# A change to a kernel

A Trainium2 kernel in Tile for eight cores. Each change is traced through the code before it is run; then its result is given, and at the end why.

## The inputs

From the reference program:

~~~python
D_MODEL = 1024
BATCH = 1
SEQ = 2048
DEPTH = 1
N_MEM = 256
HEAD_DIM = 64
SB_HEADS = 6
DSA_HEADS = 6
MEM_HEADS = 4
SB_W = SB_HEADS * HEAD_DIM
DSA_W = DSA_HEADS * HEAD_DIM
MEM_W = MEM_HEADS * HEAD_DIM
MIX_W = SB_W + DSA_W + MEM_W
KV_RANK = 128
IDX_HEADS = 8
IDX_DIM = 32
TOPK_MAX = 256
N_BUCKETS = 32
MAX_DISTANCE = 128
BLOCK_Q = 128
RMS_EPS = 1e-6
IN_SPLITS = (SB_W, SB_W, SB_W, SB_W,
             DSA_W, KV_RANK, DSA_W, IDX_HEADS * IDX_DIM, IDX_DIM, IDX_HEADS,
             MEM_W, MEM_W)
IN_COLS = sum(IN_SPLITS)
kernel_name = "hymba_sb_dsa_mem_hybrid"
_drawn_inputs = setup_float32
def setup_float32(seed: int = 0) -> dict:
    key = jax.random.key(0)
    ks = jax.random.split(key, 12)
    f32 = jnp.float32
    x = jax.random.normal(ks[0], (BATCH, SEQ, D_MODEL), f32)
    mem = jax.random.normal(ks[1], (BATCH, N_MEM, D_MODEL), f32)
    pre_norm_g = 1.0 + 0.05 * jax.random.normal(ks[2], (DEPTH, D_MODEL), f32)
    post_norm_g = 1.0 + 0.05 * jax.random.normal(ks[3], (DEPTH, D_MODEL), f32)
    w_in = jax.random.normal(ks[4], (DEPTH, D_MODEL, IN_COLS), f32) * D_MODEL ** -0.5
    w_uk = jax.random.normal(ks[5], (DEPTH, KV_RANK, DSA_HEADS, HEAD_DIM), f32) * KV_RANK ** -0.5
    w_uv = jax.random.normal(ks[6], (DEPTH, KV_RANK, DSA_HEADS, HEAD_DIM), f32) * KV_RANK ** -0.5
    kv_norm_g = 1.0 + 0.05 * jax.random.normal(ks[7], (DEPTH, KV_RANK), f32)
    w_mem_kv = jax.random.normal(ks[8], (DEPTH, D_MODEL, 2 * MEM_W), f32) * D_MODEL ** -0.5
    w_out = jax.random.normal(ks[9], (DEPTH, MIX_W, D_MODEL), f32) * MIX_W ** -0.5
    rel_bias = 0.5 * jax.random.normal(ks[10], (N_BUCKETS, DSA_HEADS), f32)
    return {"x": x, "mem": mem, "pre_norm_g": pre_norm_g, "post_norm_g": post_norm_g,
            "w_in": w_in, "w_uk": w_uk, "w_uv": w_uv, "kv_norm_g": kv_norm_g,
            "w_mem_kv": w_mem_kv, "w_out": w_out, "rel_bias": rel_bias}
def setup_float32(seed=0):
    import zlib
    import numpy as np
    out = dict(_drawn_inputs(seed))
    spreads = {}
    factors = {'kv_norm_g': 4.053}
    for name, (base, spread) in spreads.items():
        noise = np.random.default_rng([zlib.crc32(name.encode()), seed]).standard_normal(out[name].shape)
        drawn = base * np.exp(spread * noise) if base else spread * noise
        out[name] = __import__('jax').numpy.asarray(drawn.astype(out[name].dtype))
    for name, factor in factors.items():
        out[name] = (out[name] * factor).astype(out[name].dtype)
    return out
def setup_inputs():
    return {k: jnp.asarray(v).astype(jnp.bfloat16) for k, v in setup_float32(0).items()}
~~~

## The kernel

This version passes the check below. Parts that the changes do not touch are left out, as marked.

~~~python
import contextlib
import math
import numpy as np
import ml_dtypes
import concourse.bass as bass
import concourse.tile as tile
from concourse.libnrt import PhysicalAddress, get_dma_mask_from_physical, logical_to_physical_core_id
from concourse import mybir
from concourse.bass_isa import ReduceOp
from concourse.alu_op_type import AluOpType as A
AF = mybir.ActivationFunctionType
F32 = mybir.dt.float32
BF = mybir.dt.bfloat16
FH = mybir.dt.float16
FR = mybir.dt.float32r
PSUM = bass.MemoryType.PSUM
DRAM = bass.MemoryType.DRAM
ET = mybir.EngineType
D = 1024
S = 2048
NQ = 256
HD = 64
EPS = 1e-6
TOPK = 256
N_COARSE = 7
N_FINE = 10
F0 = 8
AHEAD_CARRY = 2
C_SBQ, C_SBK, C_SBV, C_SBG = 0, 384, 768, 1152
C_DQ, C_CKV, C_DG, C_IQ, C_IK, C_IW, C_MQ, C_MG = 1536, 1920, 2048, 2432, 2688, 2720, 2728, 2984
NCOL = 3240
def input_shard_spec():
    return {"w_mem_kv": (None, None, ("core_a", "core_b", "hbm"))}
def _bucket(n):
    n = np.maximum(n, 0)
    nf = np.maximum(n, 1).astype(np.float32)
    large = 16 + (np.log(nf / np.float32(16)) / np.float32(math.log(8.0)) * np.float32(16)).astype(np.int32)
    return np.where(n < 16, n, np.minimum(large, 31))
# ... lines 39 to 41 left out
    ident = np.eye(128, dtype=np.float32)
# ... lines 43 to 68 left out
def kernel(tc, ins, outs):
# ... lines 70 to 77 left out
    noff = [0]
    nn = [256 - 16 * j for j in range(16)]
    for j in range(16):
        noff.append(noff[-1] + nn[j])
    NT = noff[16]
    pid = nc.sync.partition_id()
    evs = [0]
    def evac(out_, in_, scale=None):
        evs[0] += 1
        if evs[0] % 2:
            if scale is None:
                return nc.vector.tensor_copy(out_, in_)
            else:
                return nc.vector.tensor_scalar(out_, in_, scale, None, A.mult)
        else:
            return nc.scalar.activation(out_, in_, AF.Copy, scale=1.0 if scale is None else scale)
    def held(on, f, *args, **kw):
        one = f(*args, **kw)
        for o in on if isinstance(on, list) else [on]:
            tc.add_manual_dep(one.ins, o.ins.name, mybir.DependencyInfo(
                mybir.DependencyClass.Sync, mybir.DependencyReason.DATA), reason="held")
        return one
    stack = contextlib.ExitStack()
    with stack:
        per = stack.enter_context(tc.tile_pool(name="per", bufs=1))
        tmp = stack.enter_context(tc.tile_pool(name="tmp", bufs=2))
        rl = stack.enter_context(tc.tile_pool(name="rl", bufs=8))
        ov = stack.enter_context(tc.tile_pool(name="ov", bufs=1))
        ps = stack.enter_context(tc.tile_pool(name="ps", bufs=1, space=PSUM))
        def bank(shape, dt, nm, b):
            return ps.tile(shape, dt, name=nm, offset=2048 * b)
        MSG = 768 + 256 + 256 + 256 + 128
        com = per.tile([128, 336], BF, name="com")
        core = per.tile([128, 1056], BF, name="core")
        Qa = per.tile([128, 6, 256], BF, name="Qa")
        msgall = per.tile([128, 8, MSG], BF, name="msgall")
        qlat = per.tile([128, 6, 256], BF, name="qlat")
        mqT = per.tile([128, 2, 256], BF, name="mqT")
        gate = per.tile([128, 8, 256], BF, name="gate")
        mix = per.tile([128, 8, 256], BF, name="mix")
        iq4 = per.tile([128, 4, 8, 16], FR, name="iq4")
        identh = per.tile([128, 128], FH, name="identh")
        Wall = per.tile([128, 16, 32], FH, name="Wall")
        Dt = per.tile([128, 6, 32], BF, name="Dt")
        ones = per.tile([128, 128], BF, name="ones")
        selg = per.tile([128, 4], BF, name="selg")
        qlatF = per.tile([128, 6, 256], BF, name="qlatF")
        Ex = per.tile([128, 6, 32], BF, name="Ex")
        safe = per.tile([128, 8], F32, name="safe")
        flag = per.tile([128, 1], mybir.dt.int32, name="flag")
        zer = per.tile([128, 512], BF, name="zer")
        wuv = per.tile([128, 6, 64], BF, name="wuv")
        rstd = per.tile([128, 4], F32, name="rstd")
        mhalf = per.tile([128, 1], F32, name="mhalf")
        kvg = per.tile([128, 2], F32, name="kvg")
        hl = per.tile([128, 1], F32, name="hl")
        preg = per.tile([128, 8], BF, name="preg")
        pregf = per.tile([128, 8], F32, name="pregf")
        kvgb = per.tile([128, 1], BF, name="kvgb")
        rb = per.tile([32, 6], BF, name="rb")
        rb31 = per.tile([32, 6], BF, name="rb31")
        rbd = per.tile([32, 6], BF, name="rbd")
        ss = per.tile([128, 4], F32, name="ss")
        css = per.tile([128, 2], F32, name="css")
        am = per.tile([128, 8], F32, name="am")
        ident, tri, selc = com[:, 0:128], com[:, 128:256], com[:, 256:272]
        Mq, sbm, sb01 = core[:, 0:1024], core[:, 1024:1040], core[:, 1040:1056]
        ejb = com[:, 288:336]
        o_ = [0]
        def place(nbytes):
            a = o_[0]
            o_[0] += (nbytes + 31) // 32 * 32
            return a
        O_WQ = place(32768)
        O_WK = place(14336)
        O_WI = place(4736)
        O_XKT = place(4096)
        O_XQ = place(4096)
        O_MEM = place(4096)
        O_MT = place(4096)
        O_WM = place(2048)
        O_MSG = place(3328)
        O_KT = place(1536)
        O_IK = place(1024)
        place(256)
        O_XQT = place(4096)
        O_WU = place(4096)
        O_KE = place(12288)
        O_KO = place(12288)
        O_IKA = place(8192)
        O_S = place(12288)
        O_SB = place(6144)
        O_J = place(6144)
        def ovt(shape, dt, nm, off):
            return ov.tile(shape, dt, name=nm, offset=off)
# ... lines 173 to 187 left out
        KE = ovt([128, 3, 2048], BF, "KE", O_KE)
        KO = ovt([128, 3, 2048], BF, "KO", O_KO)
        ikall = ovt([128, 8, 256], FR, "ikall", O_IKA)
        xk = ovt([128, 2, 1024], BF, "xk", O_S)
        jks = [ovt([128, 1024], BF, f"jk{i}", O_J + 2048 + 2048 * i) for i in range(2)]
        xns = [ovt([128, 1024], FH, f"xn{i}", O_S + 8192 + 2048 * i) for i in range(2)]
        wxk = ovt([128, 8, 128], BF, "wxk", O_S + 4096)
        wxw = ovt([128, 8, 128], BF, "wxw", O_S + 6144)
        x2 = ins["x"][0]
        wi = ins["w_in"][0].rearrange("(k p) c -> p k c", p=128)
        nc.sync.dma_start(xk[:], x2[bass.ds(pid * 256, 256), :].rearrange("(a p) d -> p a d", p=128))
        nc.sync.dma_start(com[:], com_d[:, :])
        xs = x2.rearrange("(i e) d -> i e d", e=8)
        nc.sync.dma_start(xq[:], xs[:, bass.ds(pid, 1), :].rearrange("(a p) e d -> p a (e d)", p=128))
        nc.sync.dma_start(preg[:], ins["pre_norm_g"][0].rearrange("(k p) -> p k", p=128),
                          allow_slow_non_contiguous=True)
        nc.sync.dma_start(wi_[:], wi[:, :, C_IQ:C_MQ])
        nc.sync.dma_start(KE[64:96, 0, :], carry_d[:, :])
        nc.sync.dma_start(rb[:], ins["rel_bias"][:, :])
        nc.sync.dma_start(rb31[:], ins["rel_bias"][31:32, :].partition_broadcast(32))
        oh = ovt([32, 32 * 128], BF, "oh", O_SB)
        nc.sync.dma_start(oh[:], oh_d[bass.ds(pid, 1), :, :].rearrange("a p c -> p (a c)"))
        nc.sync.dma_start(wk[:, :, 0:384], wi[:, :, C_SBK:C_SBV])
        nc.sync.dma_start(wk[:, :, 384:768], wi[:, :, C_SBV:C_SBG])
        nc.sync.dma_start(wk[:, :, 768:896], wi[:, :, C_CKV:C_DG])
        nc.sync.dma_start(memx[:], ins["mem"][0].rearrange("(a p) d -> p a d", p=128))
        nc.sync.dma_start(wm[:, :, 0, :], ins["w_mem_kv"][0].rearrange("(k p) c -> p k c", p=128))
        nc.vector.memset(mhalf[:], -0.5)
        nc.vector.memset(ones[:], 1.0)
        nc.vector.memset(zer[:], 0.0)
        nc.vector.memset(selg[:], 0.0)
        nc.vector.memset(selg[:, 0:1], 1.0 / 45.0)
        nc.vector.memset(selg[0:64, 1:2], 1.0 / 16.0)
        nc.vector.memset(selg[64:128, 2:3], 1.0 / 16.0)
        nc.vector.memset(selg[0:64, 3:4], 1.0 / 400.0)
        nc.vector.tensor_copy(identh[:], ident)
        nc.vector.memset(Wall[:].rearrange("p g m -> p (g m)").bitcast(F32), 0.0)
        nc.vector.memset(Qa[:].rearrange("p h q -> p (h q)").bitcast(F32), 0.0)
        nc.vector.tensor_copy(hl[:], com[:, 272:273])
        nc.vector.tensor_copy(pregf[:], preg[:])
        lastn = [None, None]
        def normT(src, i0, xt):
            for a in range(2):
                jk = jks[a]
                nc.scalar.activation(jk[:], src[:, a, :], AF.Square, accum_out=ss[:, i0 + a:i0 + a + 1])
                ms = tmp.tile([128, 1], F32, tag="ms", name="ms")
                nc.vector.tensor_scalar(ms[:], ss[:, i0 + a:i0 + a + 1], 1.0 / D, EPS, A.mult, A.add)
                lastn[0] = nc.gpsimd.tensor_tensor(rstd[:, i0 + a:i0 + a + 1], ms[:], mhalf[:, 0:1], A.pow)
                xn = xns[a]
                nc.vector.tensor_scalar(xn[:], src[:, a, :], rstd[:, i0 + a:i0 + a + 1], None, A.mult)
                pt = bank([128, 8, 128], FH, "pt", 2 + a)
                for k in range(8):
                    nc.tensor.transpose(pt[:, k, :], xn[:, k * 128:(k + 1) * 128], identh[:])
                lastn[1] = nc.vector.tensor_tensor(
                    xt[:, :, a * 128:(a + 1) * 128], pt[:],
                    pregf[:].unsqueeze(2).broadcast_to([128, 8, 128]), A.mult)
        pai = [0]
        pai_n = [2]
        def pa(early=0):
            pai[0] += 1
            b = (pai[0] % 2 if pai_n[0] == 2 else pai[0] % 3, (0, 1, 4, 5, 6, 7)[pai[0] % 6])[early]
            return bank([128, 512], F32, f"pa{pai[0]}", b)
        def nb3():
            pai[0] += 1
            return pai[0] % pai_n[0]
        def projT(xt, lhs, outp):
            for k in range(8):
                nc.tensor.matmul(outp, lhs(k), xt[:, k, :], start=(k == 0), stop=(k == 7))
        normT(xk, 0, xkT)
        nc.gpsimd.tensor_copy(wxk[:].rearrange("p k (c d) -> p k c d", c=4),
                              wi_[:, :, 256:288].unsqueeze(2).broadcast_to([128, 8, 4, 32]))
        pk = pa(True)
        projT(xkT, lambda k: wxk[:, k, :], pk[:, 0:256])
# ... lines 261 to 310 left out
        with tc.collective(replica_groups=groups,
# ... lines 312 to 323 left out
            def pin(one):
                return tc.keep_in_program_order(one)
# ... lines 326 to 330 left out
            def f_v(a, half):
# ... lines 332 to 342 left out
                ms = tmp.tile([128, 1], F32, tag="ms", name="ms")
                nc.vector.tensor_scalar(ms[:], css[:, a:a + 1], 1.0 / 128, EPS, A.mult, A.add)
                rs = tmp.tile([128, 1], F32, tag="rs", name="rs")
                nc.gpsimd.tensor_tensor(rs[:], ms[:], mhalf[:, 0:1], A.pow)
                nc.vector.tensor_scalar(mC[:, a, :], pk[:, 384:512], rs[:], None, A.mult)
            def f_sbq(t):
                pk = pa()
                for k in range(8):
                    pin(nc.tensor.matmul(pk[:, 0:256], wq[:, k, 128 * t:128 * t + 128], xqT[:, k, :],
                                         start=(k == 0), stop=(k == 7)))
                nc.vector.tensor_scalar(Qa[0:64, 2 * t, :], pk[0:64, 0:256], 0.125, None, A.mult)
                nc.scalar.activation(Qa[64:128, 2 * t + 1, :], pk[64:128, 0:256], AF.Copy, scale=0.125)
            def f_mt(a):
                pt = bank([128, 8, 128], BF, f"ptm{a}", nb3())
                for k in range(8):
                    pin(nc.tensor.transpose(pt[:, k, :], memx[:, a, k * 128:(k + 1) * 128], ident))
                nc.scalar.activation(mT[:, :, a * 128:(a + 1) * 128], pt[:], AF.Copy)
            def f_ct():
                pt = bank([128, 8, 128], BF, "ptc", nb3())
                for a in range(2):
                    pin(nc.tensor.transpose(pt[:, a, :], mC[:, a, :], ident))
                nc.vector.tensor_copy(mCT, pt[:, 0:2, :].rearrange("p a c -> p (a c)"))
            nc.gpsimd.tensor_copy(wm[:, :, 1, :], wm[:, :, 0, :])
            def f_mk():
                pk = pa()
                for k in range(8):
                    pin(nc.tensor.matmul(pk[:, 0:256], wm[:, k, :, :].rearrange("p a c -> p (a c)"), mT[:, k, :],
                                         start=(k == 0), stop=(k == 7)))
                evac(mMT, pk[:, 0:256])
            def f_mn():
                pk = pa()
                for a in range(2):
                    for k in range(8):
                        pin(nc.tensor.matmul(pk[:, a * 64:a * 64 + 64], mT[:, k, a * 128:(a + 1) * 128],
                                             wm[:, k, 0, :], start=(k == 0), stop=(k == 7)))
                evac(msg[:, 1536:1664], pk[:, 0:128])
# ... lines 379 to 393 left out
            def dots(b):
                ci, qt, kc, gb, gs = b
                rts = []
                for g, r, lim in gs:
# ... lines 398 to 403 left out
                    rt = rl.tile([128, 512], FH, tag="rt", name="rt")
# ... lines 405 to 451 left out
            n3 = cc.remote_dma_broadcast_einops(msgall[:], msg[:], remote_sem=s3, repeat="R p k -> S p R k")
            cc.wait_inc(s3, n3, acquire=[msgall[:]])
        def KQ(h):
            return (KE if h % 2 == 0 else KO), h // 2, 64 * (h % 2)
        def Vk(j, c0, c1):
            return msgall[:, j // 2, (j % 2) * 384 + c0:(j % 2) * 384 + c1]
        with tc.issue_after(last_sev[0].ins):
# ... lines 459 to 461 left out
        sm = per.tile([128, 64], F32, name="sm")
        sc = iter(range(64))
        def col():
            i = next(sc)
            return sm[:, i:i + 1]
        L = [1024, 2048]
# ... lines 468 to 470 left out
        for q in range(2):
# ... lines 472 to 475 left out
            nc.vector.memset(midf[q], 1.02)
        def step(q, src, m, width, last):
            nc.vector.tensor_scalar(junk[q][:], src, m, 0.0, A.is_ge, A.add, accum_out=cnt[q])
            nc.vector.tensor_scalar(stp[q], cnt[q], float(TOPK), 1.0 if last else 0.5, A.is_ge, A.subtract)
            return nc.vector.scalar_tensor_tensor(m, stp[q], width, m, A.mult, A.add)
        wid = per.tile([128, 2, N_COARSE], F32, name="wid")
# ... lines 482 to 491 left out
        def sharpen(q):
            return nc.scalar.activation(sh_t[q][:], s_t[q][:], AF.Relu, scale=rhw[q], bias=nb[q])
        def fine(q, it):
            return step(q, sh_t[q][:], midf[q], 0.5 ** it, it == N_FINE - 1)
        def pin(one):
            return tc.keep_in_program_order(one)
        groups_j = [[j] for j in range(8)] + [[8, 9], [10, 11, 12], [13, 14, 15]]
        SP = ovt([128, 6, NT], BF, "SP", O_WK)
        last_sp = []
        fill = []
        def add_proj(c0, done):
            st = {}
            def one(k):
                if k == 0:
                    st["pk"] = pa()
                pin(nc.tensor.matmul(st["pk"][:, 0:256], wq[:, k, c0:c0 + 128], xqT[:, k, :],
                                     start=(k == 0), stop=(k == 7)))
                if k == 7:
                    done(st["pk"])
            for k in range(8):
                fill.append(lambda k=k: one(k))
        dqs = {}
        def dq_done(t):
            def done(pk):
                dqs[t] = tmp.tile([128, 256], BF, tag=f"dq{t}", name="dq")
                nc.scalar.activation(dqs[t][:], pk[:, 0:256], AF.Copy)
            return done
        def wuk_t():
            pt = bank([128, 8, 128], BF, "ptu", nb3())
            for t in range(3):
                pin(nc.tensor.transpose(pt[:, t, :], wuk[:, t * 128:(t + 1) * 128], ident))
            nc.scalar.activation(wukT[:], pt[:, 0:3, :], AF.Copy)
        def ql(t):
            for e in range(2):
                pq = pa()
                pin(nc.tensor.matmul(pq[:, 0:256], wukT[64 * e:64 * e + 64, t, :], dqs[t][64 * e:64 * e + 64, :],
                                     start=True, stop=True))
                nc.scalar.activation(qlat[:, 2 * t + e, :], pq[:, 0:256], AF.Copy, scale=kvg[:, 1:2])
        def mq_done(t):
            return lambda pk: nc.scalar.activation(mqT[:, t, :], pk[:, 0:256], AF.Copy, scale=0.125)
        def g_done(t):
            return lambda pk: nc.scalar.activation(gate[:, t, :], pk[:, 0:256], AF.Copy)
# ... lines 534 to 541 left out
        def gate_proj(t):
            c0 = 384 + 128 * t if t < 3 else (1152 + 128 * (t - 3) if t < 6 else 1792 + 128 * (t - 6))
            add_proj(c0, g_done(t))
# ... lines 545 to 548 left out
        def bound_squares():
            nc.gpsimd.tensor_tensor(sqs[:, 0:1536], qlat[:].rearrange("p h q -> p (h q)"),
                                    qlat[:].rearrange("p h q -> p (h q)"), A.mult)
            nc.gpsimd.tensor_tensor(sqs[:, 1536:2048], mqT[:].rearrange("p h q -> p (h q)"),
                                    mqT[:].rearrange("p h q -> p (h q)"), A.mult)
            nc.gpsimd.tensor_tensor(sqs[0:64, 2048:3072].rearrange("p (h m) -> p h m", h=4),
                                    msgall[0:64, 0:4, 1280:1536], msgall[0:64, 0:4, 1280:1536], A.mult)
        def bound_sums():
# ... lines 557 to 563 left out
            bj = tmp.tile([128, 28], F32, tag="bj", name="bj")
            with tc.issue_after(last_f0[0].ins):
                nc.vector.tensor_scalar(bj[:], pb[:, 0:28], 1.0, 0.0, A.is_gt, A.add, accum_out=safe[:, 1:2])
            bad = tmp.tile([128, 1], BF, tag="bad", name="bad")
            nc.vector.scalar_tensor_tensor(bad[:], safe[:, 0:1], 4.0, safe[:, 1:2], A.is_gt, A.add)
            pg_[1] = bad
        def bound_flags():
            pb = pg_[0]
            pin(nc.tensor.matmul(pb[:, 64:65], ones[:], pg_[1][:], start=True, stop=True))
            nc.vector.tensor_scalar(safe[:, 2:3], pb[:, 64:65], 0.5, None, A.is_lt)
            last_flag[0] = nc.vector.tensor_scalar(flag[:], pb[:, 64:65], 0.5, None, A.is_gt)
# ... lines 575 to 583 left out
        def carry_sums(j0, j1):
            for j in range(j0, j1):
                n, o = nn[j], noff[j]
                for h in range(6):
                    c, s_ = pos[h]
                    pin(nc.tensor.matmul(pcs[h % 2][32 * c:32 * c + 32, s_, 16 * j:256], ejb[:, 16 - j:48 - j],
                                         SP[:, h, o:o + n], start=(c not in started), stop=False,
                                         skip_group_check=True, tile_position=(0, 32 * c)))
                    started.add(c)
        last_sh = [None]
        sh_at = {17: 0, 20: 1}
        for grp in groups_j:
            o, w = noff[grp[0]], sum(nn[j] for j in grp)
            for t in range(3):
                pz = bank([128, 2, 256], F32, f"pza{u}", 4 + u % 4)
                u += 1
                for e in range(2):
                    h = 2 * t + e
                    K, tt, r = KQ(h)
                    for j in grp:
                        x = noff[j] - o
                        pin(nc.tensor.matmul(pz[:, e, x:x + nn[j]], K[:, tt, j * 128:(j + 1) * 128],
                                             Qa[:, h, 16 * j:256], start=(e == 0 and j == grp[0]), stop=(e == 1),
                                             skip_group_check=True))
                with tc.issue_after(last_sh[0].ins) if last_sh[0] else contextlib.nullcontext():
                    last_sp.append(nc.scalar.activation(SP[:, 2 * t:2 * t + 2, o:o + w], pz[:, :, 0:w], AF.Softplus))
                if u in sh_at:
                    with tc.issue_after(last_sp[-1].ins):
                        last_sh[0] = sharpen(sh_at[u])
                    if sh_at[u] == 0:
# ... lines 614 to 617 left out
                if u == 29:
                    carry_sums(5, 10)
                while fill and len(fill) > nfill * (total - u) // total:
                    fill.pop(0)()
            for j in grp:
                oj = noff[j]
                last_mul[0] = nc.gpsimd.tensor_tensor(SP[:, :, oj:oj + 16], SP[:, :, oj:oj + 16],
                                        sb01.unsqueeze(1).broadcast_to([128, 6, 16]), A.mult)
        tc_after = contextlib.ExitStack()
        for one in last_sp[-4:]:
            tc_after.enter_context(tc.issue_after(one.ins))
        with tc_after:
            while fill:
                fill.pop(0)()
            pm_ = ovt([128, 2, 4, 256], BF, "pm_", O_S)
            rl2 = ovt([128, 2, 256], F32, "rl2", O_S + 4096)
            def mem_logits(m):
                pl = bank([128, 4, 256], F32, f"plm{m}", 4 + 2 * m)
                for h in range(4):
                    r = 64 * (h % 2)
                    pin(nc.tensor.matmul(pl[:, 2 * (h % 2) + h // 2, :],
                                         msgall[r:r + 64, h, 1280 + m * 128:1280 + m * 128 + 128],
                                         mqT[r:r + 64, h // 2, :], start=True, stop=True, skip_group_check=True))
                return nc.scalar.activation(pm_[:, m, :, :], pl[:], AF.Exp, scale=safe[:, 2:3])
            po2c = ovt([128, 2, 256], F32, "po2c", O_S + 6144)
            def mem_values():
                po2 = bank([128, 2, 256], F32, "po2", 2)
                ls2 = bank([128, 2, 256], F32, "ls2", 3)
                sto = set()
                for m in range(2):
                    for h in range(4):
                        e = h % 2
                        vv = msgall[:, 4 + h, 1536 + m * 64:1536 + m * 64 + 64]
                        pin(nc.tensor.matmul(po2[64 * e:64 * e + 64, h // 2, :], vv,
                                             pm_[:, m, 2 * (h % 2) + h // 2, :],
                                             start=(e not in sto), stop=False, skip_group_check=True))
                        pin(nc.tensor.matmul(ls2[64 * e:64 * e + 64, h // 2, :], ones[:, 0:64],
                                             pm_[:, m, 2 * (h % 2) + h // 2, :],
                                             start=(e not in sto), stop=False, skip_group_check=True))
                        sto.add(e)
                nc.scalar.activation(po2c[:], po2[:], AF.Copy)
                nc.scalar.activation(rl2[:], ls2[:], AF.Copy)
            for m in (1, 0):
                last_pm = mem_logits(m)
            with tc.issue_after(last_pm.ins):
                last_pm = nc.scalar.activation(Ex[:], Dt[:], AF.Exp, scale=safe[:, 2:3])
            carry_sums(10, 16)
            with tc.issue_after(last_mul[0].ins):
                nc.gpsimd.tensor_scalar(qlatF[:], qlat[:], safe[:, 2:3], None, A.mult)
            late = {}
            for t in (4, 5):
                add_proj(1152 + 128 * (t - 3), lambda pk, t=t: late.update({t: pk}))
            while fill:
                fill.pop(0)()
            with tc.issue_after(last_flag[0].ins):
                for it in range(F0, N_FINE):
                    fine(0, it)
                for it in range(AHEAD_CARRY):
                    last_s = fine(1, it)
            for h in (0, 1, 2, 3, 4, 5):
                c, s = pos[h]
                sl = slice(32 * c, 32 * c + 32)
                if h % 2:
                    with tc.issue_after(last_pm.ins):
                        last_th = nc.scalar.activation(Qa[sl, h, :], pcs[1][sl, s, :], AF.Copy)
                else:
# ... lines 684 to 740 left out
            def sb_values(j0, j1):
                for j in range(j0, j1):
                    n, o = nn[j], noff[j]
                    for t in range(3):
                        for e in range(2):
                            h = 2 * t + e
                            key = (t // 2, e)
                            pin(nc.tensor.matmul(po[64 * e:64 * e + 64, t, 16 * j:256], Vk(j, 64 * h, 64 * h + 64),
                                                 SP[:, h, o:o + n], start=(key not in stp_), stop=False,
                                                 skip_group_check=True))
                            stp_.add(key)
            PP = ovt([128, 6, NT], BF, "PP", O_WQ)
            def span(q, j):
                c0, c1 = max(16 * j, 128 * q), 128 * q + 128
                return c0 - 128 * q, slice(c0, c1), slice(noff[j] + c0 - 16 * j, noff[j] + c1 - 16 * j)
            pvs, lss, pys, stl = {}, {}, {}, {0: set(), 1: set()}
            EM = ovt([128, 16, 6, 32], BF, "EM", O_IKA)
            def masked(j):
                n, o = nn[j], noff[j]
                w = min(32, n)
                mk = maskT[:, j, 16 * j:256]
                nc.gpsimd.tensor_tensor(EM[:, j, :, 0:w], Ex[:, :, 0:w],
                                        mk[:, 0:w].unsqueeze(1).broadcast_to([128, 6, w]), A.mult)
                if n > w:
                    nc.vector.tensor_tensor(PP[:, :, o + w:o + n], PP[:, :, o + w:o + n],
                                            mk[:, w:n].unsqueeze(1).broadcast_to([128, 6, n - w]), A.mult)
                return nc.vector.tensor_tensor(PP[:, :, o:o + w], PP[:, :, o:o + w], EM[:, j, :, 0:w], A.mult)
            def values(q, j0, j1):
                if q not in pvs:
                    pvs[q] = bank([128, 6, 128], F32, f"pv{q}", 2 + 2 * q)
                for j in range(j0, j1):
                    x, cs, sl = span(q, j)
                    cN = msgall[:, j // 2, 768 + (j % 2) * 128:768 + (j % 2) * 128 + 128]
                    for h0, h1 in ((0, 4), (4, 6)):
                        pin(nc.tensor.matmul(pvs[q][:, h0:h1, x:128], cN, PP[:, h0:h1, sl], start=(j == 0),
                                             stop=(j == 8 * q + 7), skip_group_check=True))
            d_steps = {0: lambda: masks(0), 1: lambda: sb_values(0, 3), 2: lambda: masks(1),
                       3: lambda: sb_values(3, 6), 4: lambda: sb_values(6, 9), 5: lambda: sb_values(9, 12),
                       6: lambda: sb_values(12, 16), 7: lambda: values(0, 0, 3), 8: lambda: values(0, 3, 6),
                       9: lambda: values(0, 6, 8)}
            u = 0
            for gi, grp in enumerate(groups_j):
                o, w = noff[grp[0]], sum(nn[j] for j in grp)
                for i in range(3):
                    pl = bank([128, 2, 256], F32, f"pl{u}", 4 + u % 4)
                    u += 1
                    for j in grp:
                        x, n = noff[j] - o, nn[j]
                        cT = msgall[:, j // 2, 1024 + (j % 2) * 128:1024 + (j % 2) * 128 + 128]
                        pin(nc.tensor.matmul(pl[:, :, x:x + n], cT, qlatF[:, 2 * i:2 * i + 2, 16 * j:256],
                                             start=(j == grp[0]), stop=True, skip_group_check=True))
                    nc.scalar.activation(PP[:, 2 * i:2 * i + 2, o:o + w], pl[:, :, 0:w], AF.Exp)
                if gi in d_steps:
                    d_steps[gi]()
                if gi == 2:
                    for j in (0, 1, 2):
                        last_m = masked(j)
                elif gi > 2:
                    for j in grp:
                        last_m = masked(j)
            for t in range(3):
                nc.vector.scalar_tensor_tensor(mix[:, t, :], po[:, t, :], 0.5, gate[:, t, :], A.mult, A.mult)
            with tc.issue_after(last_m.ins):
                nc.vector.reciprocal(rl2[:], rl2[:])
                nc.vector.scalar_tensor_tensor(rl2[:], rl2[:], 0.5, gate[:, 6:8, :], A.mult, A.mult)
                nc.vector.tensor_tensor(mix[:, 6:8, :], po2c[:], rl2[:], A.mult)
            wo = ovt([128, 8, 1024], BF, "wo", O_MEM)
            nc.sync.dma_start(wo[:], ins["w_out"][0].rearrange("(k p) c -> p k c", p=128))
            postg = ovt([128, 1024], BF, "postg", O_WQ + 26112)
            nc.sync.dma_start(postg[:], ins["post_norm_g"][0:1, :].partition_broadcast(128))
            xq2 = ovt([128, 2, 1024], BF, "xq2", O_WQ + 28160)
            nc.sync.dma_start(xq2[:], xs[:, bass.ds(pid, 1), :].rearrange("(a p) e d -> p a (e d)", p=128))
            yb = ovt([128, 2, 1024], BF, "yb", O_SB)
            nc.gpsimd.tensor_scalar(postg[:], postg[:], 32.0, None, A.mult)
            T0, T1, T2, T3 = [ovt([128, 6, 256], F32, f"T{i}", O_KE + 6144 * i) for i in range(4)]
            pms = ovt([128, 2, 4, 256], BF, "pms", O_S)
            rls = ovt([128, 2, 256], F32, "rls", O_S + 4096)
            need = nc.values_load(flag[0:1, 0:1], engines=[ET.Pool, ET.PE, ET.DVE, ET.Activation], min_val=0, max_val=1)
            with tc.If(need != 0):
                fl4 = [t[:].rearrange("p h q -> p (h q)")[:, 0:1024] for t in (T0, T1, T2, T3)]
                for m in range(2):
                    pl = bank([128, 4, 256], F32, f"pls{m}", 4 + 2 * m)
                    for h in range(4):
                        r = 64 * (h % 2)
                        nc.tensor.matmul(pl[:, 2 * (h % 2) + h // 2, :],
                                         msgall[r:r + 64, h, 1280 + m * 128:1280 + m * 128 + 128],
                                         mqT[r:r + 64, h // 2, :], start=True, stop=True, skip_group_check=True)
                    nc.vector.tensor_copy(fl4[m], pl[:].rearrange("p h q -> p (h q)"))
                    nc.gpsimd.partition_all_reduce(fl4[2 + m], fl4[m], channels=128, reduce_op=ReduceOp.max)
                nc.vector.tensor_tensor(fl4[2], fl4[2], fl4[3], A.max)
                for m in range(2):
                    nc.vector.tensor_tensor(fl4[m], fl4[m], fl4[2], A.subtract)
                    nc.scalar.activation(pms[:, m, :, :].rearrange("p h q -> p (h q)"), fl4[m], AF.Exp)
                po2 = bank([128, 2, 256], F32, "po2s", 4)
                ls2 = bank([128, 2, 256], F32, "ls2s", 5)
                sto = set()
                for m in range(2):
                    for h in range(4):
                        e = h % 2
                        vv = msgall[:, 4 + h, 1536 + m * 64:1536 + m * 64 + 64]
                        for dst, lhs in ((po2, vv), (ls2, ones[:, 0:64])):
                            nc.tensor.matmul(dst[64 * e:64 * e + 64, h // 2, :], lhs,
                                             pms[:, m, 2 * (h % 2) + h // 2, :], start=(e not in sto), stop=False,
                                             skip_group_check=True)
                        sto.add(e)
                nc.vector.reciprocal(rls[:], ls2[:])
                nc.vector.scalar_tensor_tensor(rls[:], rls[:], 0.5, gate[:, 6:8, :], A.mult, A.mult)
                nc.vector.tensor_tensor(mix[:, 6:8, :], po2[:], rls[:], A.mult)
                def slow_logits(j):
                    n, nbw = nn[j], min(32, nn[j])
                    cT = msgall[:, j // 2, 1024 + (j % 2) * 128:1024 + (j % 2) * 128 + 128]
                    pls = []
                    for i in range(3):
                        pl = bank([128, 2, 256], F32, f"plx{i}", 4 + i)
                        nc.tensor.matmul(pl[:, :, 0:n], cT, qlat[:, 2 * i:2 * i + 2, 16 * j:256],
                                         start=True, stop=False, skip_group_check=True)
                        nc.tensor.matmul(pl[:, :, 0:nbw], ident, Dt[:, 2 * i:2 * i + 2, 0:nbw],
                                         start=False, stop=True, skip_group_check=True)
                        pls.append(pl)
                    return pls
                for j in range(16):
                    n, c0 = nn[j], 16 * j
                    lg = T0[:].rearrange("p h q -> p (h q)")[:, 0:6 * n].rearrange("p (h q) -> p h q", h=6)
                    mx = T1[:].rearrange("p h q -> p (h q)")[:, 0:6 * n].rearrange("p (h q) -> p h q", h=6)
                    mk = maskT[:, j, c0:256]
                    pls = slow_logits(j)
                    nc.vector.tensor_scalar(T3[:, 0, 0:n], mk, 1e30, 1e30, A.mult, A.subtract)
                    for i in range(3):
                        nc.vector.tensor_tensor(lg[:, 2 * i:2 * i + 2, :], pls[i][:, :, 0:n],
                                                mk.unsqueeze(1).broadcast_to([128, 2, n]), A.mult)
                    nc.vector.tensor_tensor(lg, lg, T3[:, 0:1, 0:n].broadcast_to([128, 6, n]), A.add)
                    nc.gpsimd.partition_all_reduce(mx if j else T2[:], lg, channels=128, reduce_op=ReduceOp.max)
                    if j:
                        nc.vector.tensor_tensor(T2[:, :, c0:256], T2[:, :, c0:256], mx, A.max)
                for j in range(16):
                    n, c0, o = nn[j], 16 * j, noff[j]
                    pls = slow_logits(j)
                    for i in range(3):
                        hs = slice(2 * i, 2 * i + 2)
                        nc.vector.tensor_tensor(T0[:, hs, 0:n], pls[i][:, :, 0:n], T2[:, hs, c0:256], A.subtract)
                    nc.vector.tensor_scalar(T0[:, :, 0:n], T0[:, :, 0:n], 0.0, None, A.min)
                    nc.scalar.activation(PP[:, :, o:o + n], T0[:, :, 0:n], AF.Exp)
                    nc.vector.tensor_tensor(PP[:, :, o:o + n], PP[:, :, o:o + n],
                                            maskT[:, j, c0:256].unsqueeze(1).broadcast_to([128, 6, n]), A.mult)
            def sums(q, j0, j1):
                if q not in lss:
                    lss[q] = bank([128, 3, 128], F32, f"lsum{q}", q)
                for j in range(j0, j1):
                    x, cs, sl = span(q, j)
                    for t in range(3):
                        for e in range(2):
                            pin(nc.tensor.matmul(lss[q][64 * e:64 * e + 64, t, x:128], ones[:, 0:64], PP[:, 2 * t + e, sl],
                                                 start=(e not in stl[q]), stop=False, skip_group_check=True))
                            stl[q].add(e)
            def project(q, ks):
                if q not in pys:
                    pys[q] = [bank([128, 512], F32, f"py{q}{c}", 6 + c) for c in range(2)]
                for c in range(2):
                    for k in ks:
                        pin(nc.tensor.matmul(pys[q][c][:], mix[:, k, 128 * q:128 * q + 128],
                                             wo[:, k, c * 512:(c + 1) * 512], start=(k == 0), stop=(k == 5)))
            def inverse(q):
                gl = ovt([128, 3, 128], F32, f"gl{q}", O_WK + 4096 * q)
                nc.vector.reciprocal(gl[:], lss[q][:])
                nc.vector.scalar_tensor_tensor(gl[:], gl[:], 0.5, gate[:, 3:6, 128 * q:128 * q + 128], A.mult, A.mult)
                return gl
            def up(q, gl):
                ol = ovt([128, 6, 128], BF, f"ol{q}", O_WK + 4096 * q + 2048)
                nc.scalar.activation(ol[:, 0:4, :], pvs[q][:, 0:4, :], AF.Copy)
                nc.vector.tensor_copy(ol[:, 4:6, :], pvs[q][:, 4:6, :])
                pd = bank([128, 3, 128], F32, f"pdo{q}", 2)
                for t in range(3):
                    for e in range(2):
                        pin(nc.tensor.matmul(pd[64 * e:64 * e + 64, t, :], wuv[:, 2 * t + e, :], ol[:, 2 * t + e, :],
                                             start=True, stop=True, skip_group_check=True))
                nc.vector.tensor_tensor(mix[:, 3:6, 128 * q:128 * q + 128], pd[:], gl[:], A.mult)
            def finish(q):
                jk = ovt([128, 1024], BF, f"jko{q}", O_J + 2048 * q)
                s1 = tmp.tile([128, 2], F32, tag="s1", name="s1")
                for c in range(2):
                    nc.scalar.activation(jk[:, 512 * c:512 * c + 512], pys[q][c][:], AF.Square,
                                         accum_out=s1[:, c:c + 1])
                s1b = tmp.tile([128, 1], F32, tag="s1b", name="s1b")
                nc.vector.scalar_tensor_tensor(s1b[:], s1[:, 0:1], EPS * D, s1[:, 1:2], A.add, A.add)
                s2 = tmp.tile([128, 1], F32, tag="rs", name="s2")
                nc.gpsimd.tensor_tensor(s2[:], s1b[:], mhalf[:, 0:1], A.pow)
                yf = ovt([128, 1024], F32, f"yf{q}", O_S + 4096 * q)
                for c in range(2):
                    cs = slice(512 * c, 512 * c + 512)
                    nc.vector.scalar_tensor_tensor(yf[:, cs], pys[q][c][:], s2[:], postg[:, cs], A.mult, A.mult)
                    eng = nc.gpsimd if c == 0 else nc.vector
                    eng.tensor_tensor(yb[:, q, cs], yf[:, cs], xq2[:, q, cs], A.add)
            def send(cc, q):
                for arm in tc.SwitchCoreId([ET.Pool], n=128):
                    rank = arm.logical % 8
                    phys = [logical_to_physical_core_id(arm.logical - rank + r, arm.node_id_4, trn_type="TRN2")
                            for r in range(8)]
                    to = PhysicalAddress.from_phys(phys[0])
                    cc.remote_dma(yall[:, q, rank, :], yb[:, q, :], remote_sem=cc.sems[q], pid=to.pnc,
                                  routing_id=to.rid, dma_engine_mask=get_dma_mask_from_physical(arm.pa.phys, phys[0]))
                    if rank == 0:
                        cc.wait_inc(cc.sems[q], sum(bin(get_dma_mask_from_physical(p, phys[0])).count("1")
                                                    for p in phys), acquire=[yall[:, q, :, :]])
            def store(q):
                with tc.If(pid == 0):
                    nc.sync.dma_start(out[0, q * 1024:(q + 1) * 1024, :].rearrange("(p r) d -> p r d", r=8),
                                      yall[:, q, :, :])
            yall = ovt([128, 2, 8, 1024], BF, "yall", O_KE)
            early, late_k = (0, 1, 2, 6, 7), (3, 4, 5)
            sums(0, 0, 8)
            gl0 = inverse(0)
            project(0, early)
            values(1, 0, 8)
            up(0, gl0)
            with tc.collective(replica_groups=groups, shared_outs=[yall[:]], sems=2) as cc:
                sums(1, 0, 8)
                project(0, late_k)
                finish(0)
                send(cc, 0)
                store(0)
                sums(1, 8, 16)
                gl1 = inverse(1)
                values(1, 8, 12)
                project(1, early)
                values(1, 12, 16)
                up(1, gl1)
                project(1, late_k)
# ... lines 968 to 971 left out
~~~

## The check

Each version is built for the chip and then run in the instruction-level simulator with its race detector on. The run must end, and the outputs must be finite and agree with the reference within bounds. A version can fail by a data race, a semaphore race, a deadlock, NaN or inf, wrong values, a read of memory that it has not written, or a refusal by the build. The simulator fills memory that was never written with NaN and refuses most reads of bytes that still belong to an earlier tile. Tile gives a tile its slot at its first write; tiles of one tag take their slots in the order in which the code first writes them, while other ready work may be reordered; a deadlock over slots is found when the kernel is built.

## Change 1, to the kernel above

~~~diff
--- before.py
+++ after.py
@@ -128,6 +128,8 @@
         zer = per.tile([128, 512], BF, name="zer")
         wuv = per.tile([128, 6, 64], BF, name="wuv")
         rstd = per.tile([128, 4], F32, name="rstd")
+        po2c = per.tile([128, 2, 256], F32, name="po2c")
+        rl2 = per.tile([128, 2, 256], F32, name="rl2")
         mhalf = per.tile([128, 1], F32, name="mhalf")
         kvg = per.tile([128, 2], F32, name="kvg")
         hl = per.tile([128, 1], F32, name="hl")
@@ -216,7 +218,7 @@
         nc.vector.memset(ones[:], 1.0)
         nc.vector.memset(zer[:], 0.0)
         nc.vector.memset(selg[:], 0.0)
-        nc.vector.memset(selg[:, 0:1], 1.0 / 45.0)
+        nc.vector.memset(selg[:, 0:1], 45.0)
         nc.vector.memset(selg[0:64, 1:2], 1.0 / 16.0)
         nc.vector.memset(selg[64:128, 2:3], 1.0 / 16.0)
         nc.vector.memset(selg[0:64, 3:4], 1.0 / 400.0)
@@ -630,7 +632,6 @@
             while fill:
                 fill.pop(0)()
             pm_ = ovt([128, 2, 4, 256], BF, "pm_", O_S)
-            rl2 = ovt([128, 2, 256], F32, "rl2", O_S + 4096)
             def mem_logits(m):
                 pl = bank([128, 4, 256], F32, f"plm{m}", 4 + 2 * m)
                 for h in range(4):
@@ -639,7 +640,6 @@
                                          msgall[r:r + 64, h, 1280 + m * 128:1280 + m * 128 + 128],
                                          mqT[r:r + 64, h // 2, :], start=True, stop=True, skip_group_check=True))
                 return nc.scalar.activation(pm_[:, m, :, :], pl[:], AF.Exp, scale=safe[:, 2:3])
-            po2c = ovt([128, 2, 256], F32, "po2c", O_S + 6144)
             def mem_values():
                 po2 = bank([128, 2, 256], F32, "po2", 2)
                 ls2 = bank([128, 2, 256], F32, "ls2", 3)
@@ -800,10 +800,6 @@
                         last_m = masked(j)
             for t in range(3):
                 nc.vector.scalar_tensor_tensor(mix[:, t, :], po[:, t, :], 0.5, gate[:, t, :], A.mult, A.mult)
-            with tc.issue_after(last_m.ins):
-                nc.vector.reciprocal(rl2[:], rl2[:])
-                nc.vector.scalar_tensor_tensor(rl2[:], rl2[:], 0.5, gate[:, 6:8, :], A.mult, A.mult)
-                nc.vector.tensor_tensor(mix[:, 6:8, :], po2c[:], rl2[:], A.mult)
             wo = ovt([128, 8, 1024], BF, "wo", O_MEM)
             nc.sync.dma_start(wo[:], ins["w_out"][0].rearrange("(k p) c -> p k c", p=128))
             postg = ovt([128, 1024], BF, "postg", O_WQ + 26112)
@@ -812,10 +808,10 @@
             nc.sync.dma_start(xq2[:], xs[:, bass.ds(pid, 1), :].rearrange("(a p) e d -> p a (e d)", p=128))
             yb = ovt([128, 2, 1024], BF, "yb", O_SB)
             nc.gpsimd.tensor_scalar(postg[:], postg[:], 32.0, None, A.mult)
-            T0, T1, T2, T3 = [ovt([128, 6, 256], F32, f"T{i}", O_KE + 6144 * i) for i in range(4)]
-            pms = ovt([128, 2, 4, 256], BF, "pms", O_S)
-            rls = ovt([128, 2, 256], F32, "rls", O_S + 4096)
-            need = nc.values_load(flag[0:1, 0:1], engines=[ET.Pool, ET.PE, ET.DVE, ET.Activation], min_val=0, max_val=1)
+            T0, T1, T2, T3 = [ovt([128, 6, 256], F32, f"T{i}", O_WK + 6144 * i) for i in range(4)]
+            pms = ovt([128, 2, 4, 256], BF, "pms", O_J)
+            U = ovt([128, 16, 6, 256], BF, "U", O_KE)
+            need = nc.values_load(flag[0:1, 0:1], engines=[ET.Pool, ET.PE, ET.DVE, ET.Activation, ET.SP], min_val=0, max_val=1)
             with tc.If(need != 0):
                 fl4 = [t[:].rearrange("p h q -> p (h q)")[:, 0:1024] for t in (T0, T1, T2, T3)]
                 for m in range(2):
@@ -843,45 +839,50 @@
                                              pms[:, m, 2 * (h % 2) + h // 2, :], start=(e not in sto), stop=False,
                                              skip_group_check=True)
                         sto.add(e)
-                nc.vector.reciprocal(rls[:], ls2[:])
-                nc.vector.scalar_tensor_tensor(rls[:], rls[:], 0.5, gate[:, 6:8, :], A.mult, A.mult)
-                nc.vector.tensor_tensor(mix[:, 6:8, :], po2[:], rls[:], A.mult)
-                def slow_logits(j):
-                    n, nbw = nn[j], min(32, nn[j])
-                    cT = msgall[:, j // 2, 1024 + (j % 2) * 128:1024 + (j % 2) * 128 + 128]
-                    pls = []
+                nc.vector.tensor_copy(po2c[:], po2[:])
+                nc.vector.tensor_copy(rl2[:], ls2[:])
+                nc.vector.memset(T2[:], -1e30)
+                plx = [bank([128, 2, 256], F32, f"plx{i}", 4 + i) for i in range(3)]
+                def slow_logits(jj, a, last):
+                    cT = msgall[:, jj, 1024 + a * 128:1024 + a * 128 + 128] if last else \
+                        msgall[:, bass.ds(jj, 1), 1024 + a * 128:1024 + a * 128 + 128].rearrange("p o k -> p (o k)")
+                    w = 16 if last and a else 32
+                    c0 = jj * 32 + 16 * a
                     for i in range(3):
-                        pl = bank([128, 2, 256], F32, f"plx{i}", 4 + i)
-                        nc.tensor.matmul(pl[:, :, 0:n], cT, qlat[:, 2 * i:2 * i + 2, 16 * j:256],
-                                         start=True, stop=False, skip_group_check=True)
-                        nc.tensor.matmul(pl[:, :, 0:nbw], ident, Dt[:, 2 * i:2 * i + 2, 0:nbw],
-                                         start=False, stop=True, skip_group_check=True)
-                        pls.append(pl)
-                    return pls
+                        nc.tensor.matmul(plx[i][:], cT, qlat[:, 2 * i:2 * i + 2, :], start=True, stop=False,
+                                         skip_group_check=True)
+                        nc.tensor.matmul(plx[i][:, :, c0:c0 + w] if last else plx[i][:, :, bass.ds(c0, w)], ident,
+                                         Dt[:, 2 * i:2 * i + 2, 0:w], start=False, stop=True, skip_group_check=True)
+                def maxima(jj, a, last=False):
+                    mk = maskT[:, 2 * jj + a, :] if last else \
+                        maskT[:, bass.ds(2 * jj + a, 1), :].rearrange("p o q -> p (o q)")
+                    slow_logits(jj, a, last)
+                    nc.vector.tensor_scalar(T3[:, 0, :], mk, 1e30, 1e30, A.mult, A.subtract)
+                    for i in range(3):
+                        nc.vector.tensor_tensor(T0[:, 2 * i:2 * i + 2, :], plx[i][:],
+                                                mk.unsqueeze(1).broadcast_to([128, 2, 256]), A.mult)
+                    nc.vector.tensor_tensor(T0[:], T0[:], T3[:, 0:1, :].broadcast_to([128, 6, 256]), A.add)
+                    nc.gpsimd.partition_all_reduce(T1[:], T0[:], channels=128, reduce_op=ReduceOp.max)
+                    nc.vector.tensor_tensor(T2[:], T2[:], T1[:], A.max)
+                def weights(jj, a, last=False):
+                    slow_logits(jj, a, last)
+                    for i in range(3):
+                        nc.vector.tensor_tensor(T0[:, 2 * i:2 * i + 2, :], plx[i][:], T2[:, 2 * i:2 * i + 2, :],
+                                                A.subtract)
+                    nc.vector.tensor_scalar(T0[:], T0[:], 0.0, None, A.min)
+                    dst = U[:, 2 * jj + a, :, :] if last else \
+                        U[:, bass.ds(2 * jj + a, 1), :, :].rearrange("p o h q -> p (o h) q")
+                    nc.scalar.activation(dst, T0[:], AF.Exp)
+                for part in (maxima, weights):
+                    with tc.For_i(0, 7) as jj:
+                        for a in range(2):
+                            part(jj, a)
+                    for a in range(2):
+                        part(7, a, True)
                 for j in range(16):
-                    n, c0 = nn[j], 16 * j
-                    lg = T0[:].rearrange("p h q -> p (h q)")[:, 0:6 * n].rearrange("p (h q) -> p h q", h=6)
-                    mx = T1[:].rearrange("p h q -> p (h q)")[:, 0:6 * n].rearrange("p (h q) -> p h q", h=6)
-                    mk = maskT[:, j, c0:256]
-                    pls = slow_logits(j)
-                    nc.vector.tensor_scalar(T3[:, 0, 0:n], mk, 1e30, 1e30, A.mult, A.subtract)
-                    for i in range(3):
-                        nc.vector.tensor_tensor(lg[:, 2 * i:2 * i + 2, :], pls[i][:, :, 0:n],
-                                                mk.unsqueeze(1).broadcast_to([128, 2, n]), A.mult)
-                    nc.vector.tensor_tensor(lg, lg, T3[:, 0:1, 0:n].broadcast_to([128, 6, n]), A.add)
-                    nc.gpsimd.partition_all_reduce(mx if j else T2[:], lg, channels=128, reduce_op=ReduceOp.max)
-                    if j:
-                        nc.vector.tensor_tensor(T2[:, :, c0:256], T2[:, :, c0:256], mx, A.max)
-                for j in range(16):
-                    n, c0, o = nn[j], 16 * j, noff[j]
-                    pls = slow_logits(j)
-                    for i in range(3):
-                        hs = slice(2 * i, 2 * i + 2)
-                        nc.vector.tensor_tensor(T0[:, hs, 0:n], pls[i][:, :, 0:n], T2[:, hs, c0:256], A.subtract)
-                    nc.vector.tensor_scalar(T0[:, :, 0:n], T0[:, :, 0:n], 0.0, None, A.min)
-                    nc.scalar.activation(PP[:, :, o:o + n], T0[:, :, 0:n], AF.Exp)
-                    nc.vector.tensor_tensor(PP[:, :, o:o + n], PP[:, :, o:o + n],
-                                            maskT[:, j, c0:256].unsqueeze(1).broadcast_to([128, 6, n]), A.mult)
+                    nc.vector.tensor_tensor(PP[:, :, noff[j]:noff[j + 1]], U[:, j, :, 16 * j:256],
+                                            maskT[:, j, 16 * j:256].unsqueeze(1).broadcast_to([128, 6, nn[j]]), A.mult)
+                values(0, 0, 8)
             def sums(q, j0, j1):
                 if q not in lss:
                     lss[q] = bank([128, 3, 128], F32, f"lsum{q}", q)
@@ -945,6 +946,9 @@
                 with tc.If(pid == 0):
                     nc.sync.dma_start(out[0, q * 1024:(q + 1) * 1024, :].rearrange("(p r) d -> p r d", r=8),
                                       yall[:, q, :, :])
+            nc.vector.reciprocal(rl2[:], rl2[:])
+            nc.vector.scalar_tensor_tensor(rl2[:], rl2[:], 0.5, gate[:, 6:8, :], A.mult, A.mult)
+            nc.vector.tensor_tensor(mix[:, 6:8, :], po2c[:], rl2[:], A.mult)
             yall = ovt([128, 2, 8, 1024], BF, "yall", O_KE)
             early, late_k = (0, 1, 2, 6, 7), (3, 4, 5)
             sums(0, 0, 8)
~~~

### Trace

1. The diff, in order.
 - Adds `po2c` and `rl2` to `per` (2048 bytes each) and removes the `ovt` ones at O_S+6144 and O_S+4096.
 - `selg[:, 0:1]` goes from 1/45 to 45.
 - Moves the reciprocal, the 0.5·gate product and the `mix[:, 6:8, :]` product from before the If to after it.
 - T0..T3 move from O_KE to O_WK, `pms` from O_S to O_J; `rls` goes; `U` arrives at O_KE; `values_load` gains ET.SP.
 - Inside the If, `po2`/`ls2` are copied to `po2c`/`rl2`, T2 is filled, and `plx` (banks 4, 5, 6) is made once.
 - `maxima` and `weights` run over all 256 columns, in `tc.For_i(0, 7)` plus a static last pair; PP comes from U times mask; `values(0, 0, 8)` follows.

2. `selg`. 45 is exact in bf16. The sums that use it are partly left out (`bound_sums`). A factor 2025 larger in one column feeds `A.is_gt` 1.0 counts, so the flag very likely becomes 1 on these inputs and `safe[:, 2:3]` becomes 0. Fast-path exponentials scaled by 0 stay finite. The If body must then give the result, so it is traced as executed.

3. Space. Visible `per`: com 672, core 2112, Qa 3072, msgall 26624, qlat 3072, mqT 1024, gate 4096, mix 4096, iq4 2048, identh 256, Wall 1024, Dt 384, ones 256, qlatF 3072, Ex 384, zer 1024, wuv 768, sm 256, and about 576 of small tiles padded to 32: 54816. The arena is 141952, `rl` is 8·1024 = 8192, visible `tmp` about 3648. Sum 208608; with 4096 more, 212704. The Trainium skill gives about 208 KiB, 212992. The visible sum fits by only about 100 bytes; hidden tiles leave some doubt, not a finding.

4. Arena overlaps. O_WK = 32768, so T0..T3 take 32768..57344, over SP (32768..58880), whose last printed reader is `sb_values(12, 16)` before the If. `wo` starts at 60032: clear. U is 16·6·256·2 = 49152 bytes: 84608..133760, over EM (109184..115328) and `pm_` (117376..121472), both read before the If. It also covers `yb` (129664..133760), first written in `finish`, after U's last read. `yall` at O_KE comes later too. `pms` at 135808..139904 precedes `jko`. Tile orders these by release. The place of maskT lies in left-out lines.

5. Does moving `po2c`/`rl2` lose a value? Both are written by `mem_values` (fast) and overwritten in the If by `nc.vector.tensor_copy(po2c[:], po2[:])` and its twin. Each copy takes one PSUM input. The reciprocal afterwards serves both paths, and `project(0, early)`, which reads k = 6 and 7, comes later. Closed.

6. PSUM. `po2s` and `ls2s` hold banks 4 and 5; the copies read them before `plx` first writes there. Each `plx[i]` is 2·256 fp32 = 2048 bytes, one bank. The full-width matmul with `start=True` clears and sets every column's bit; the ident matmul with `start=False` then adds on its window, as the Trainium skill's PSUM page describes. Does the window stay inside? jj=0, a=0: c0=0, w=32. jj=3, a=1: c0=112, w=32. jj=6, a=1: c0=208, ending 240. Last pair: 224..256 and 240..256 with w=16. All inside, matching the old offset 16j and width min(32, nn[j]). The register-held outputs are fp32, so the narrow-write hazard does not arise.

7. `weights`. Tile index 2·jj+a runs 0..13 in the loop, 14 and 15 statically, so all of U is written before the PP loop reads it. U columns below 16j hold exp of something at most 0 and are not read: the read is `U[:, j, :, 16 * j:256]`. The destination rearranges to [128, 6, 256], matching T0. Closed.

8. `values(0, 0, 8)`. pvs[0] covers banks 2 and 3. For j=0 both head groups use `start=True`, one per bank, clearing the earlier sums; j=1..7 accumulate. This replaces pvs from the old PP, and `up(0, gl0)` reads afterwards. Closed.

9. `maxima` and its mask. Old read: `mk = maskT[:, j, c0:256]`, c0 = 16j. New read: `maskT[:, bass.ds(2 * jj + a, 1), :]`, all 256 columns, and for the last pair `maskT[:, 2 * jj + a, :]`. Who writes columns below 16j?
 - j=0: c0=0, the same columns as before.
 - j=7 (jj=3, a=1): columns 0..111 are new, in query half 0.
 - j=8 (jj=4, a=0): columns 0..127 are new, all of query half 0 against key tile 8.
 - j=15: columns 0..239 are new; 0..127 again belong to half 0.

10. Is there a writer for key tiles 8..15 in half 0? The masks are made per half by `masks(0)` and `masks(1)`, whose bodies are left out. The printed `L = [1024, 2048]` gives half 0 scores over 1024 keys, eight tiles of 128. Half 0's values run over j = 0..7 only (`values(0, 0, 3)`, `(0, 3, 6)`, `(0, 6, 8)`). Every printed read before the change takes maskT from 16j or later: `masked` uses `maskT[:, j, 16 * j:256]`, and the old slow path did too. So nothing printed demands columns 0..127 of tiles 8..15, half 0 has no scores to fill them, and the diff adds no memset of maskT. For j below 8 a 128-wide write would cover the extra columns.

11. What would follow? With the flag set, the first such trip is jj=4, a=0. `tensor_scalar(T3[:, 0, :], mk, ...)` reads those 128 columns, either never written (NaN) or holding an earlier tile's bytes. T0 = plx·mk + T3 carries that into `partition_all_reduce` and T2's maximum for columns 0..127, which `weights` subtracts for every tile. The harm is not confined to discarded columns. A zero fill in the left-out lines would alone prevent it.

12. Remaining places. For_i inside If, with PSUM and SBUF indices from a loop register: register counts and the default step are builder behaviour, no finding. ET.SP joins the flag load, so the queue has the branch value. GpSimd works on SBUF tiles only in the new code. The back edge is a full barrier, so T0, T1 and `plx` reuse across trips is ordered.

13. Weighing. Windows, banks, arena overlaps and the mix move close. Two doubts stay: the tight space total and the widened mask read. The second follows from printed widths and is reached once the flag is set, so the forecast is a read of unwritten or foreign bytes in maskT, with some room left for the hidden mask code.

Verdict before the run: it reads memory that it has not written, or goes out of bounds (chance of passing: 36 in 100).

### Result

The version read memory that it had not written, or went out of bounds.

~~~text
concourse.bass_interp.WorkerFailure: Worker process crashed during simulation: 1 (exit code 1), 2 (exit code 1), 3 (exit code 1), 4 (exit code 1), 5 (exit code 1), 6 (exit code 1), 7 (exit code 1), 8 (exit code 1)
Worker 1 raised RuntimeError: Attempt to read data for sbuf tensor maskT_1414 (id: 133) accessed memory that's potentially conflicting with
- wuk_158 (line 174, id: 53)
(The other workers' errors are in this exception's `raised`, and on stderr.)
~~~

## Trying a fix

Steps 9 to 11 found this: the widened `mk` in `maxima` reads columns below 16j. The message's `maskT_1414` (id 133) is that tile; `wuk_158` (line 174, id 53) is the earlier tile still owning the unwritten bytes. Zeros there mean masked and keep the full-width loop.

~~~diff
--- before.py
+++ after.py
@@ -843,4 +843,6 @@
                 nc.vector.tensor_copy(rl2[:], ls2[:])
                 nc.vector.memset(T2[:], -1e30)
+                for j in range(1, 16):
+                    nc.vector.memset(maskT[:, j, 0:16 * j], 0.0)
                 plx = [bank([128, 2, 256], F32, f"plx{i}", 4 + i) for i in range(3)]
                 def slow_logits(jj, a, last):
~~~

Every column below 16j that `maxima` newly reads gets a zero first, so its term becomes -1e30 and never beats key tile 0. `PP` is built from columns at or above 16j, which stay untouched. No tile or space is added. The risk is a fault behind this one: register-indexed `U` and `maskT` accesses in the loops, or `values(0, 0, 8)` inside the If. Both look sound, so passing is likelier than not. Chance of passing: 77 in 100.

The patched version passed the check.

The run confirms that zeros below column 16j remove the refused read and that nothing behind it fails; it was not run on a chip. The patch cures the fault and gives up no part of the change. The fifteen Vector memsets inside the If reach wider than tiles 8 to 15, columns 0 to 127, where steps 9 and 10 found no writer. No other printed mask read needs mending.

## Why change 1 failed

The rule comes from the check: most reads may touch only bytes that their own tile has written. Before the change, the starts at 16j in `masked` and in the old slow path kept every printed read of `maskT` clear of the unfilled block.

Whether a chip's result would be harmed depends on the leftover bytes (not run). They would act as mask factors: T3 is (mk − 1)·1e30, so a factor well below 1 leaves T0 hugely negative and it loses the maximum to any admitted key. Only a factor of about 1 or more could shift T2 and so what `weights` subtracts in columns 0 to 127. `w_uk` is drawn as a normal times 128 to the power −0.5, so its values, if the block holds them and is read as bf16 (the dtype of `maskT` is not printed), would lie well below 1 and leave the maximum alone. The message names `wuk` alone, and what else the block held is not printed.

The trace in hindsight. Steps 9 and 10 decided it: the widened read, then the block that no printed line fills. Step 10 rested partly on the left-out mask code, and step 2's flag on left-out `bound_sums`. Step 11 left two cases open, NaN or an earlier tile's bytes; the run settled the second, and the patched version bears out that zeros there are enough. Step 3's space doubt closes too, since both builds got as far as simulation. Step 11 overstates the harm: an earlier tile's finite bytes shift the maximum only where the factor is about 1 or more, which `wuk` values read as bf16 would not be.

To carry over. When a per-tile slice such as `c0:256` is widened to full rows so that a loop can use one shape, check who writes every added element, tile by tile, even where the results computed from them are later discarded.
